# A change to a kernel

A Trainium2 kernel in raw Bass. Each change is traced through the code before it is run; then its result is given, and at the end why.

## The inputs

From the reference program:

~~~python
D_MODEL = 1024
BATCH = 1
SEQ = 512
DEPTH = 1
EXPAND = 2
D_MIX = EXPAND * D_MODEL
HEAD_DIM = 64
D_SSM = D_MIX // 2
D_ATT = D_MIX - D_SSM
H_SSM = D_SSM // HEAD_DIM
H_ATT = D_ATT // HEAD_DIM
SSM_GROUPS = 2
SSM_HPG = H_SSM // SSM_GROUPS
D_STATE = 128
CONV_K = 4
CONV_DIM = D_SSM + 2 * SSM_GROUPS * D_STATE
SSD_CHUNK = 128
DT_MIN = 0.001
DT_MAX = 0.1
ATT_BLOCK = 128
N_EXPERT_GROUPS = 4
EXPERTS_PER_GROUP = 8
N_EXPERTS = N_EXPERT_GROUPS * EXPERTS_PER_GROUP
D_EXPERT = D_MODEL // 4
TOP_K_IN_GROUP = 2
EPS = 1e-6
OFF_Z = 0
OFF_XBC = OFF_Z + D_SSM
OFF_DT = OFF_XBC + CONV_DIM
OFF_Q = OFF_DT + H_SSM
OFF_K = OFF_Q + D_ATT
OFF_V = OFF_K + D_ATT
OFF_F = OFF_V + D_ATT
IN_COLS = OFF_F + H_ATT
kernel_name = "hybrid_ssd_fox_hmoe"
_drawn_inputs = setup_inputs
def setup_inputs(seed: int = 0) -> dict:
    key = jax.random.key(seed)
    ks = jax.random.split(key, 24)
    f32 = jnp.float32
    nrm = lambda k, shp, sc: (jax.random.normal(k, shp, f32) * sc).astype(f32)
    gain = lambda k, shp: 1.0 + 0.05 * jax.random.normal(k, shp, f32)
    dt0 = jnp.exp(jax.random.uniform(ks[5], (DEPTH, H_SSM), f32, np.log(DT_MIN), np.log(DT_MAX)))
    return {
        "x": jax.random.normal(ks[0], (BATCH, SEQ, D_MODEL), f32),
        "norm_mix_w": gain(ks[1], (DEPTH, D_MODEL)),
        "w_in": nrm(ks[2], (DEPTH, D_MODEL, IN_COLS), D_MODEL ** -0.5),
        "conv_w": nrm(ks[3], (DEPTH, CONV_K, CONV_DIM), CONV_K ** -0.5),
        "conv_b": nrm(ks[4], (DEPTH, CONV_DIM), 0.01),
        "dt_bias": dt0 + jnp.log(-jnp.expm1(-dt0)),
        "a_log": jnp.log(jax.random.uniform(ks[6], (DEPTH, H_SSM), f32, 1.0, 16.0)),
        "d_skip": gain(ks[7], (DEPTH, H_SSM)),
        "ssm_norm_w": gain(ks[8], (DEPTH, D_SSM)),
        "q_norm_w": gain(ks[9], (DEPTH, HEAD_DIM)),
        "k_norm_w": gain(ks[10], (DEPTH, HEAD_DIM)),
        "fox_f_bias": 3.0 + 0.5 * jax.random.normal(ks[11], (DEPTH, H_ATT), f32),
        "att_out_norm_w": gain(ks[12], (DEPTH, D_ATT)),
        "w_out": nrm(ks[13], (DEPTH, D_MIX, D_MODEL), D_MIX ** -0.5),
        "norm_ffn_w": gain(ks[14], (DEPTH, D_MODEL)),
        "w_router_group": nrm(ks[15], (DEPTH, D_MODEL, N_EXPERT_GROUPS), D_MODEL ** -0.5),
        "b_router_group": nrm(ks[16], (DEPTH, N_EXPERT_GROUPS), 0.01),
        "w_router_expert": nrm(ks[17], (DEPTH, D_MODEL, N_EXPERTS), D_MODEL ** -0.5),
        "b_router_expert": nrm(ks[18], (DEPTH, N_EXPERTS), 0.01),
        "w_expert_gate": nrm(ks[19], (DEPTH, N_EXPERTS, D_MODEL, D_EXPERT), D_MODEL ** -0.5),
        "w_expert_up": nrm(ks[20], (DEPTH, N_EXPERTS, D_MODEL, D_EXPERT), D_MODEL ** -0.5),
        "w_expert_down": nrm(ks[21], (DEPTH, N_EXPERTS, D_EXPERT, D_MODEL), D_EXPERT ** -0.5),
    }
def setup_inputs(seed=0):
    import zlib
    import numpy as np
    out = dict(_drawn_inputs(seed))
    spreads = {}
    factors = {'conv_b': 4.764, 'b_router_group': 7.827, 'b_router_expert': 6.448}
    for name, (base, spread) in spreads.items():
        noise = np.random.default_rng([zlib.crc32(name.encode()), seed]).standard_normal(out[name].shape)
        drawn = base * np.exp(spread * noise) if base else spread * noise
        out[name] = __import__('jax').numpy.asarray(drawn.astype(out[name].dtype))
    for name, factor in factors.items():
        out[name] = (out[name] * factor).astype(out[name].dtype)
    return out
~~~

## The kernel

This version passes the check below. Parts that the changes do not touch are left out, as marked.

~~~python
from contextlib import ExitStack
import concourse.bass as bass
from concourse import mybir
ALU = mybir.AluOpType
ACT = mybir.ActivationFunctionType
AX = mybir.AxisListType.X
F32 = mybir.dt.float32
F32R = mybir.dt.float32r
BF16 = mybir.dt.bfloat16
I32 = mybir.dt.int32
P = 128
D = 1024
T = 512
TC = T // P
KC = D // P
H = 16
HD = 64
# ... lines 18 to 25 left out
NG, NEG = 4, 8
NE = NG * NEG
DE = 256
# ... lines 29 to 35 left out
RAW = 6
HL = 10
BLOCKS = ([("xbc", 2), ("xbc", 0), ("xbc", 1), ("z", 0), ("z", 1), ("q", 0), ("q", 1), ("k", 0), ("k", 1),
           ("v", 0), ("v", 1), ("so", 0), ("so", 1), ("ao", 0), ("ao", 1)])
NSLOT = len(BLOCKS) * KC
N_XBC, N_Z, N_QK, N_V, N_SO, N_AO, N_END = 0, 12, 20, 36, 44, 52, 60
FEAT = [8, 9, 10, 11, 0, 1, 2, 3, 4, 5, 6, 7]
TRANSPOSED = [n for n in range(12) if FEAT[n] < 10]
T_X, T_QK, T_SY, T_P, T_AY, T_XN, T_END = 8, 18, 34, 42, 106, 114, 122
NU = TC * H
CV_MIX, CV_SSM, CV_ATT, CV_TAP, CV_CB, CV_Q, CV_K, CV_N = 0, 8, 16, 24, 72, 84, 85, 86
def hybrid_layer(nc, x, norm_mix_w, w_in, conv_w, conv_b, dt_bias, a_log, d_skip, ssm_norm_w, q_norm_w, k_norm_w,
# ... lines 48 to 50 left out
    xn_dram = nc.dram_tensor("xn_rows", [T, D], F32).ap()
    slots_dram = nc.dram_tensor("slots", [T * NE, 4], I32).ap()
    slots_by_pos = slots_dram.rearrange("(s e) w -> s (e w)", e=NE)
    with ExitStack() as ctx:
        uid = [0]
        def sb(name, shape, dt=F32, where=ctx):
            return where.enter_context(nc.sbuf_tensor("s_" + name, shape, dt))
        def overlay(name, kbytes, *groups):
            got = {}
            for group in groups:
                with ExitStack() as inner:
                    for n, shape, dt in group:
                        got[n] = sb(n, shape, dt, inner)
            sb(name, [P, kbytes * 256])
            return got
        sems = {}
        def sem(name):
            if name not in sems:
                sems[name] = ctx.enter_context(nc.semaphore(name))
            return sems[name]
# ... lines 71 to 81 stand in the diff
        m.update(overlay("region_s", 51,
                         [("hTl", [P, KC, T], F32R), ("Btm", [P, TC, 256], F32), ("BC", [P, 4, T], F32),
                          ("up", [P, 2, T + 3], F32), ("acc", [P, 2, T], F32), ("xs", [P, 2, T], F32), ("dtfT", [32, T], F32)],
                         [("pad_s", [P, 28 * 256], F32), ("dec", [P, 2, BLK], F32), ("M", [P, 2, BLK], F32), ("Xs", [P, DS], F32),
                          ("Hst", [P, DS], F32), ("y", [P, DS], F32), ("yo", [P, BLK], F32), ("cbs", [P, 256], F32)],
                         [("gu0", [P, 2, 2, KC, DE], F32), ("dn0", [P, 2, 2, D], F32)]))
        m.update(overlay("region_t", 14,
                         [("sq", [P, BLK], F32), ("qn", [P, 2, BLK], F32), ("slot_init", [P, 512], I32),
# ... lines 90 to 100 stand in the diff
        zs = sb("zs", [P, TC, D])
        ident, tri, stri, ones = (sb(n, [P, P]) for n in ("ident", "tri", "stri", "ones"))
        ident_b, mask_ssd, mask_att = (sb(n, [P, P], BF16) for n in ("ident_b", "mask_ssd", "mask_att"))
        hsel = sb("hsel", [96, 32], BF16)
        crow = sb("crow", [96, T], BF16)
        cvec = sb("cvec", [P, CV_N])
        qkw = sb("qkw", [P, 1])
        eps = sb("eps", [P, 1])
        brow = sb("brow", [P, 32])
        alog, dskip = sb("alog", [P, H]), sb("dskip", [P, H])
        rbias = sb("rbias", [P, NG + NE])
        sp, lf, cum, tot = (sb(n, [P, TC, 32]) for n in ("sp", "lf", "cum", "tot"))
        ncum, ecum, dte, etot = (sb(n, [P, TC, H]) for n in ("ncum", "ecum", "dte", "etot"))
        ea = sb("ea", [P, H])
        ssq, rln, rx = (sb(n, [P, 4]) for n in ("ssq", "rln", "rx"))
        yss, yln, rs_s = (sb(n, [P, 4]) for n in ("yss", "yln", "rs_s"))
        ass, aln, rs_a = (sb(n, [P, 4]) for n in ("ass", "aln", "rs_a"))
        fss, fln, rf = (sb(n, [P, 4]) for n in ("fss", "fln", "rf"))
        qss, qr = (sb(n, [P, 16, 8]) for n in ("qss", "qr"))
        nmax, rsum, rinv = (sb(n, [P, NU]) for n in ("nmax", "rsum", "rinv"))
# ... lines 121 to 131 stand in the diff
        most_i = sb("most_i", [P, 1], I32)
        slots = m["slots"]
        slot = m["slot"]
        spare = sb("spare", [1, 1])
        ps = [ctx.enter_context(nc.psum_tensor(f"bank{i}", [P, 512], F32)) for i in range(8)]
        raw, wh, wl = m["raw"], m["wh"], m["wl"]
        xin, hTf, hTh, hTl = m["xin"], m["hTf"], m["hTh"], m["hTl"]
        qT, kT, X, ya = m["qT"], m["kT"], m["X"], m["ya"]
        Btm, BC, up, acc, xs = m["Btm"], m["BC"], m["up"], m["acc"], m["xs"]
        dec, M, Xs, Hst, y, yo, cbs = (m[n] for n in ("dec", "M", "Xs", "Hst", "y", "yo", "cbs"))
        Pe, PT, yTf = m["Pe"], m["PT"], m["yTf"]
# ... lines 143 to 151 stand in the diff
            return ap.unsqueeze(len(ap.shape)).broadcast_to(list(shape))
        def slot_source(i):
            kind, j = BLOCKS[i // KC]
# ... lines 155 to 160 left out
        def pass_read(eng, n):
            if n < N_Z:
                eng.wait_ge(sem("up_copied"), n + 1)
            elif n < N_QK:
                eng.wait_ge(sem("z_silu"), n - N_Z + 1)
            elif n < N_V:
                eng.wait_ge(sem("qk_scaled"), n - N_QK + 1)
            elif n < N_SO:
                eng.wait_ge(sem("v_copied"), n - N_V + 1)
            else:
                eng.wait_ge(sem("residual_added"), n - N_SO + 1)
        def slot_read(eng, i):
            b, k = divmod(i, KC)
            if k < KC - 1:
                eng.wait_ge(sem("slot_used"), b * (KC - 1) + k + 1)
            else:
                eng.wait_ge(sem("pass_done"), 4 * b + 4)
        def low_made(eng, what, i):
            eng.wait_ge(sem(f"{what}_low_{'dve' if i % 2 else 'pool'}"), i // 2 + 1)
        def low_part(eng, what, i, low, full, high):
            eng.wait_ge(sem(what + "_high"), i + 1)
# ... lines 182 to 195 left out
        def t_read(eng, i):
            if i < T_X:
                eng.wait_ge(sem("hT_scaled"), i + 1)
            elif i < T_QK:
                eng.wait_ge(sem("x_rows"), i - T_X + 1)
            elif i < T_SY:
                eng.wait_ge(sem("qkT_stored"), i - T_QK + 1)
            elif i < T_P:
                eng.wait_ge(sem("yT_scaled"), i - T_SY + 1)
            elif i < T_AY:
                pt_stored(eng, i - T_P)
# ... lines 207 to 213 stand in the diff
            return ps[2 + i % 2]
        def load_weight_slot(sp, i):
            if i >= RAW:
                low_made(sp, "w", i - RAW)
            sp.dma_start(raw[:, i % RAW, :], slot_source(i)).then_inc(sem(f"raw_in{i % RAW}"), 16)
# ... lines 219 to 222 left out
        def load_gate_up(sp, p, b, wrap=False):
            e = p % NPAIR if wrap else p
            for half in range(2):
                for which, w in ((0, w_expert_gate), (1, w_expert_up)):
                    src = w[0][bass.ds(e + half * NPAIR, 1)].rearrange("e (k p) f -> p (e k) f", p=P)
                    sp.dma_start(m[f"gu{b}"][:, half, which, :, :], src).then_inc(sem(f"gu_in{b}"), 16)
        def load_down(sp, p, b, wrap=False):
            e = p % NPAIR if wrap else p
            for half in range(2):
                src = w_expert_down[0][bass.ds(e + half * NPAIR, 1)].rearrange("e (k p) n -> p (e k) n", p=P)
                sp.dma_start(m[f"dn{b}"][:, half, :, :], src).then_inc(sem(f"dn_in{b}"), 16)
        def load_experts(sp, p, b, free, wrap=False):
# ... lines 235 to 238 left out
        def experts(eng, expert):
# ... lines 240 to 244 left out
            eng.wait_ge(sem("most_known"), 1)
# ... lines 246 to 252 left out
        def _(sp):
# ... lines 254 to 258 left out
            for i in range(N_AO // 4 * KC):
# ... lines 260 to 262 left out
            sp.dma_start(zs[:, :, :], x.rearrange("(c p) d -> p c d", p=P)).then_inc(sem("residual_in"), 16)
            for i in range(N_AO // 4 * KC, NSLOT):
                load_weight_slot(sp, i)
# ... lines 266 to 281 stand in the diff
                load_experts(sp, it * 2 + 1, 0, it * 2)
                load_experts(sp, it * 2 + 2, 1, it * 2 + 1)
            load_experts(sp, NPAIR - 1, 0, NPAIR - 2)
            sp.wait_ge(sem("most_known"), 1)
# ... lines 286 to 296 left out
        def _(pool):
            count = [0]
            def step():
                count[0] += 1
                return count[0]
            pool.memset(ones[:], 1.0).then_inc(sem("const_ones"), 1)
            pool.memset(ident[:], 0.0).then_inc(sem("pool_seq"), 1)
            pool.wait_ge(sem("pool_seq"), step())
# ... lines 305 to 312 left out
            pool.tensor_copy(ident_b[:], ident[:]).then_inc(sem("pool_seq"), 1)
            pool.wait_ge(sem("pool_seq"), step())
            pool.memset(mask_ssd[:], 0.0).then_inc(sem("pool_seq"), 1)
            pool.wait_ge(sem("pool_seq"), step())
            pool.memset(mask_att[:], 0.0).then_inc(sem("pool_seq"), 1)
            pool.wait_ge(sem("pool_seq"), step())
            pool.affine_select(out=mask_ssd[:], in_=mask_ssd[:], compare_op=ALU.is_ge, fill=MASKED, base=0,
                               pattern=[[1, P]], channel_multiplier=-1).then_inc(sem("pool_seq"), 1)
            pool.wait_ge(sem("pool_seq"), step())
            pool.affine_select(out=mask_att[:], in_=mask_att[:], compare_op=ALU.is_ge, fill=MASKED, base=0,
                               pattern=[[-1, P]], channel_multiplier=1).then_inc(sem("pool_seq"), 1)
            pool.wait_ge(sem("pool_seq"), step())
            pool.memset(hsel[:], 0.0).then_inc(sem("pool_seq"), 1)
            pool.wait_ge(sem("pool_seq"), step())
            for part in range(3):
                last = pool.affine_select(out=hsel[:], in_=hsel[:], compare_op=ALU.not_equal, fill=1.0, base=-32 * part,
                                          pattern=[[-1, 32]], channel_multiplier=1)
                if part < 2:
                    last.then_inc(sem("pool_seq"), 1)
                    pool.wait_ge(sem("pool_seq"), step())
            last.then_inc(sem("const_masks"), 1)
            pool.iota(iota[:], [[1, NE]], base=0, channel_multiplier=0, allow_small_or_imprecise_dtypes=True)\
                .then_inc(sem("pool_seq"), 1)
            pool.wait_ge(sem("pool_seq"), step())
# ... lines 337 to 342 stand in the diff
            pool.memset(init[:].rearrange("p (s w) -> p s w", w=4)[:, :, 1], NO_ROW).then_inc(sem("pool_seq"), 1)
            pool.wait_ge(sem("pool_seq"), step())
            pool.dma_start(slots_dram.rearrange("(p s) w -> p (s w)", p=P), init[:]).then_inc(sem("slots_cleared"), 16)
# ... lines 346 to 360 left out
            def gate(c):
                pool.wait_ge(sem("y_whole"), 2 * c + 2)
                pool.wait_ge(sem("z_silu"), TC + c + 1)
                pool.tensor_tensor(zs[:, c, :], y[:], zs[:, c, :], ALU.mult).then_inc(sem("gated"), 1)
# ... lines 365 to 384 left out
            pool.wait_ge(sem("payload_ready"), 1)
            for k in range(2):
                for c in range(TC):
                    pool.indirect_dma_start(
                        out=slots_dram[:, :], out_offset=bass.IndirectOffsetOnAxis(ap=dest_i[:, k, c:c + 1], axis=0),
                        in_=pay[:, k, c, :], in_offset=None).then_inc(sem("slots_moved"), 16)
            pool.wait_ge(sem("slots_moved"), 16 * (2 * TC))
            pool.wait_ge(sem("xn_out"), 16 * TC)
            def held(n):
                pool.wait_ge(sem("pool_seq"), n + count[0])
                pool.tensor_tensor(spare[0:1, 0:1], ones[0:1, 0:1], ones[0:1, 0:1], ALU.mult).then_inc(sem("pool_seq"), 1)
            def gather(p, r4, n):
# ... lines 397 to 404 left out
                pool.tensor_copy(slot[:, r4, :], slots[:, bass.ds(p, 1), :].rearrange("p a w -> p (a w)"))\
                    .then_inc(sem("pool_seq"), 1)
# ... lines 407 to 410 left out
            def gather_more(p, r4, n, row):
# ... lines 412 to 423 left out
                pool.indirect_dma_start(out=m["xg"][:, j, :], out_offset=None, in_=xn_dram[:, :],
                                        in_offset=bass.IndirectOffsetOnAxis(ap=slot[:, r4, 0:1], axis=0))\
                    .then_inc(sem(f"xg_in{j}"), 16)
            def scatter(p, r4, n):
# ... lines 428 to 431 left out
                pool.wait_ge(sem("y_scaled_dve"), p + 1)
                held(n)
# ... lines 434 to 440 stand in the diff
            pool.wait_ge(sem("slots_moved"), 16 * (2 * TC + 2))
            gather(0, 0, 0)
# ... lines 443 to 453 left out
            pool.wait_ge(sem("most_known"), 1)
# ... lines 455 to 465 left out
        def _(act):
# ... lines 467 to 471 left out
            for r, w in ((CV_Q, q_norm_w), (CV_K, k_norm_w)):
                for half in range(2):
                    act.dma_start(vecs[r:r + 1, half * HD:(half + 1) * HD], w[0:1, :]).then_inc(sem("vec_in"), 16)
# ... lines 475 to 478 left out
            act.dma_start(rbias[:, 0:NG], b_router_group[0].partition_broadcast(P)).then_inc(sem("rbias_in"), 16)
            act.dma_start(rbias[:, NG:], b_router_expert[0].partition_broadcast(P)).then_inc(sem("rbias_in"), 16)
# ... lines 481 to 494 left out
            for k in range(KC):
                act.wait_ge(sem("hT_scaled"), k + 1)
                act.activation(hTh[:, k, :], hTf[:, k, :], ACT.Copy).then_inc(sem("hT_high"), 1)
# ... lines 498 to 524 left out
                act.wait_ge(sem("pass_done"), n + 1)
# ... lines 526 to 538 left out
                act.wait_ge(sem("pass_done"), n + 1)
# ... lines 540 to 543 left out
                act.wait_ge(sem("pass_done"), N_QK + i + 1)
# ... lines 545 to 590 left out
                act.wait_ge(sem("pass_done"), n + 1)
# ... lines 592 to 600 left out
            def y_high(k, group):
                act.wait_ge(sem("yT_scaled"), group * KC + k + 1)
                if k == 0:
                    act.wait_ge(sem("pass_done"), N_SO - 1 if group == 0 else N_AO - 1 + 1)
                hi = (hTh, m["ayTh"])[group]
                act.activation(hi[:, k, :], yTf[:, k % 2, :], ACT.Copy).then_inc(sem("yT_high"), 1)
            for k in range(KC):
                y_high(k, 0)
            for n in range(N_SO, N_AO):
                act.wait_ge(sem("pass_done"), n + 1)
# ... lines 611 to 618 left out
            def pt_store(v):
                n = P * (v // H + 1)
                act.wait_ge(sem("p_transposed"), v + 1)
                if v >= 2:
                    act.wait_ge(sem("pv_done"), v - 1)
                act.activation(PT[:, v % 2, 0:n], tbank(T_P + v)[:, 0:n], ACT.Copy).then_inc(sem("pt_stored_act"), 1)
# ... lines 625 to 631 left out
            for c in range(TC):
# ... lines 633 to 635 left out
                else:
                    act.wait_ge(sem("p_transposed"), NU)
# ... lines 638 to 640 left out
            for k in range(KC):
                if k == 0:
                    act.wait_ge(sem("s_done"), NU)
                y_high(k, 1)
            for n in range(N_AO, N_AO + 4):
                act.wait_ge(sem("pass_done"), n + 1)
                highs_after(n)
            act.preload_act_table_set("natural_log")
            act.dma_start(m["wffn"][:], norm_ffn_w[0].partition_broadcast(P)).then_inc(sem("wffn_in"), 16)
            act.dma_start(wr[:, :, 0:NG], w_router_group[0].rearrange("(k p) g -> p k g", p=P)).then_inc(sem("wr_in"), 16)
            act.dma_start(wr[:, :, NG:], w_router_expert[0].rearrange("(k p) g -> p k g", p=P)).then_inc(sem("wr_in"), 16)
            for c in range(TC):
                act.wait_ge(sem("residual_added"), 12 + c + 1)
                if c:
                    act.wait_ge(sem("f_squared"), c)
                act.activation(m["xnT"][:, 0:2, :].rearrange("p k t -> p (k t)"), zs[:, c, :], ACT.Square, accum_out=fss[:, c:c + 1]).then_inc(sem("f_squared"), 1)
            act.wait_ge(sem("f_squared"), TC)
# ... lines 658 to 667 stand in the diff
            act.activation(e2, e2, ACT.Exp).then_inc(sem("pair_exp"), 1)
            def expert(p, r4, first=False):
                j = r4 % 2
# ... lines 671 to 673 left out
                act.activation(m["xgT"][:, j, 0:4, :].rearrange("p k t -> p (k t)"), ps[2][:], ACT.Copy).then_inc(sem("xgT_act"), 1)
# ... lines 675 to 677 left out
                act.activation(m["sg"][:], ps[j][:, 0:DE], ACT.Silu).then_inc(sem("gate_silu"), 1)
# ... lines 679 to 685 left out
        def _(pe):
            pe.wait_ge(sem("const_ident"), 1)
            pe.wait_ge(sem("vec_in"), 16 * 9)
            pe.transpose(ps[7][:, 0:CV_N], vecs[:], ident[0:CV_N, 0:CV_N]).then_inc(sem("cvec_done"), 1)
# ... lines 690 to 705 left out
            def one_pass(n):
# ... lines 707 to 710 left out
                if n in (N_AO, N_AO + 1):
                    pe.wait_ge(sem("ya_stored"), 6 + n - N_AO + 1)
# ... lines 713 to 732 left out
                last.then_inc(sem("pass_done"), 1)
# ... lines 734 to 747 left out
            def small_cums():
# ... lines 749 to 751 left out
                flat = lf[:].rearrange("p c h -> p (c h)")
# ... lines 753 to 891 left out
            def pv(v):
# ... lines 893 to 905 left out
                last.then_inc(sem("pv_done"), 1)
            pe.wait_ge(sem("v_copied"), 8)
            pe.wait_ge(sem("qkT_stored"), 16)
            for v in range(NU + 3):
                if v < NU:
                    scores(v)
                if 1 <= v <= NU:
# ... lines 913 to 915 left out
            pe.wait_ge(sem("ya_stored"), 8)
            for k in range(KC):
# ... lines 918 to 942 stand in the diff
                if not first or j:
                    pe.wait_ge(sem("xgT_act"), p)
                    pe.wait_ge(sem("xgT_dve"), p)
                for k in range(KC):
                    last = pe.transpose(ps[2 + k // 4][:, (k % 4) * P:(k % 4 + 1) * P], m["xg"][:, j, k * P:(k + 1) * P], ident[:])
# ... lines 948 to 982 left out
        def _(dve):
            count = [0]
            def step():
                count[0] += 1
                return count[0]
            dve.memset(eps[:], EPS).then_inc(sem("eps_set"), 1)
            dve.wait_ge(sem("eps_set"), 1)
            dve.memset(up[:, :, 0:3], 0.0).then_inc(sem("dve_seq"), 1)
            dve.wait_ge(sem("dve_seq"), step())
# ... lines 992 to 994 left out
            dve.scalar_tensor_tensor(out=qkw[:], in0=cvec[:, CV_Q:CV_Q + 1], scalar=HD ** -0.5, in1=cvec[:, CV_K:CV_K + 1],
                                     op0=ALU.mult, op1=ALU.mult).then_inc(sem("qkw_known"), 1)
# ... lines 997 to 1014 left out
                .then_inc(sem("dve_seq"), 1)
            dve.wait_ge(sem("dve_seq"), step())
            dve.tensor_scalar(u[:, :, H:], u[:, :, H:], -1.0, None, ALU.mult).then_inc(sem("dve_seq"), 1)
            dve.wait_ge(sem("dve_seq"), step())
# ... lines 1019 to 1024 left out
            dve.reciprocal(rw[:], w1[:]).then_inc(sem("dve_seq"), 1)
            dve.wait_ge(sem("dve_seq"), step())
            dve.scalar_tensor_tensor(out=cor[:], in0=w1[:], scalar=-1.0, in1=ew[:], op0=ALU.add, op1=ALU.subtract)\
                .then_inc(sem("dve_seq"), 1)
            dve.wait_ge(sem("dve_seq"), step())
            dve.tensor_tensor(cor[:], cor[:], rw[:], ALU.mult).then_inc(sem("dve_seq"), 1)
            dve.wait_ge(sem("dve_seq"), step())
            dve.wait_ge(sem("dt_ln"), 1)
            dve.tensor_tensor(sp[:], ab[:], cor[:], ALU.subtract).then_inc(sem("dve_seq"), 1)
            dve.wait_ge(sem("dve_seq"), step())
            dve.scalar_tensor_tensor(out=sp[:], in0=u[:], scalar=0.0, in1=sp[:], op0=ALU.max, op1=ALU.add)\
                .then_inc(sem("dve_seq"), 1)
            dve.wait_ge(sem("dve_seq"), step())
# ... lines 1038 to 1040 left out
                .then_inc(sem("dve_seq"), 1)
            dve.wait_ge(sem("dve_seq"), step())
# ... lines 1043 to 1045 left out
            dve.tensor_copy(cum[:], ps[7][:, 0:P].rearrange("p (c h) -> p c h", c=TC)).then_inc(sem("dve_seq"), 1)
            dve.wait_ge(sem("dve_seq"), step())
            dve.tensor_copy(tot[:], ps[7][:, P:2 * P].rearrange("p (c h) -> p c h", c=TC)).then_inc(sem("dve_seq"), 1)
            dve.wait_ge(sem("dve_seq"), step())
            for c in range(TC - 1):
                dve.tensor_tensor(cum[:, c + 1:, H:], cum[:, c + 1:, H:],
                                  tot[:, c:c + 1, H:].broadcast_to([P, TC - 1 - c, H]), ALU.add).then_inc(sem("dve_seq"), 1)
                dve.wait_ge(sem("dve_seq"), step())
            dve.tensor_scalar(cum[:, :, H:], cum[:, :, H:], -1.0, None, ALU.mult).then_inc(sem("dve_seq"), 1)
            dve.wait_ge(sem("dve_seq"), step())
            dve.tensor_scalar(ncum[:], cum[:, :, 0:H], -1.0, None, ALU.mult).then_inc(sem("dve_seq"), 1)
            dve.wait_ge(sem("dve_seq"), step())
            dve.tensor_tensor(res[:, :, 0:H], tot[:, :, 0:H], cum[:, :, 0:H], ALU.subtract).then_inc(sem("ends_known"), 1)
            dve.wait_ge(sem("ends_known"), 1)
            dve.tensor_copy(cb3[:, :, 0:32], cum[:]).then_inc(sem("dve_seq"), 1)
            dve.wait_ge(sem("dve_seq"), step())
            dve.tensor_tensor(u[:], cum[:], cb3[:, :, 0:32], ALU.subtract).then_inc(sem("dve_seq"), 1)
            dve.wait_ge(sem("dve_seq"), step())
            dve.tensor_copy(cb3[:, :, 32:64], u[:]).then_inc(sem("dve_seq"), 1)
            dve.wait_ge(sem("dve_seq"), step())
            dve.tensor_tensor(u[:], u[:], cb3[:, :, 32:64], ALU.subtract).then_inc(sem("dve_seq"), 1)
            dve.wait_ge(sem("dve_seq"), step())
# ... lines 1068 to 1084 left out
                    .then_inc(sem("dve_seq"), 1)
                dve.wait_ge(sem("dve_seq"), step())
# ... lines 1087 to 1089 left out
                        ins.then_inc(sem("dve_seq"), 1)
                        dve.wait_ge(sem("dve_seq"), step())
# ... lines 1092 to 1151 left out
                        .then_inc(sem("dve_seq"), 1)
                    dve.wait_ge(sem("dve_seq"), step())
# ... lines 1154 to 1186 left out
            def add_residual(i):
                n = N_SO + i
                dve.wait_ge(sem("pass_done"), n + 1)
# ... lines 1190 to 1205 left out
            def row_max(v):
                n = P * (v // H + 1)
                dve.wait_ge(sem("s_done"), v + 1)
                dve.tensor_reduce(nmax[:, v:v + 1], ps[4 + v % 3][:, 0:n], AX, ALU.max, negate=True).then_inc(sem("max_known"), 1)
            def pt_store(v):
                n = P * (v // H + 1)
                dve.wait_ge(sem("p_transposed"), v + 1)
                if v >= 2:
                    dve.wait_ge(sem("pv_done"), v - 1)
                dve.tensor_copy(PT[:, v % 2, 0:n], tbank(T_P + v)[:, 0:n]).then_inc(sem("pt_stored_dve"), 1)
            def ya_store(w):
                qb, g = divmod(w, 2)
                dve.wait_ge(sem("pv_done"), 8 * w + 8)
                dve.reciprocal(rinv[:, 8 * w:8 * w + 8], rsum[:, 8 * w:8 * w + 8]).then_inc(sem("dve_seq"), 1)
                dve.wait_ge(sem("dve_seq"), step())
                if w == 0:
                    dve.wait_ge(sem("pass_done"), N_AO)
                dve.tensor_tensor(heads(ya[:, qb, g * BLK:(g + 1) * BLK]), heads(ps[w % 2][:]), over(rinv[:, 8 * w:8 * w + 8], P, 8, HD),
                                  ALU.mult).then_inc(sem("ya_stored"), 1)
# ... lines 1225 to 1234 left out
            for i in range(8, 16):
                add_residual(i)
            dve.wait_ge(sem("f_rstd"), 1)
# ... lines 1238 to 1252 stand in the diff
                dve.tensor_tensor(tmp, vals, over(top, P, TC, n), ALU.is_lt).then_inc(sem("dve_seq"), 1)
                dve.wait_ge(sem("dve_seq"), step())
                dve.scalar_tensor_tensor(out=tmp, in0=tmp, scalar=float(NE), in1=iota[:, 0:n].unsqueeze(1).broadcast_to([P, TC, n]),
                                         op0=ALU.mult, op1=ALU.add).then_inc(sem("dve_seq"), 1)
                dve.wait_ge(sem("dve_seq"), step())
                dve.tensor_reduce(at, tmp, AX, ALU.min).then_inc(sem("dve_seq"), 1)
                dve.wait_ge(sem("dve_seq"), step())
            def one_hot(dst, at, n):
                dve.tensor_tensor(dst, iota[:, 0:n].unsqueeze(1).broadcast_to([P, TC, n]), over(at, P, TC, n), ALU.is_equal)\
                    .then_inc(sem("dve_seq"), 1)
                dve.wait_ge(sem("dve_seq"), step())
            groups = lg[:, :, 0:NG]
            first_max(groups, gm, gi, goh[:], NG)
# ... lines 1266 to 1280 stand in the diff
            dve.scalar_tensor_tensor(out=sel2[:], in0=oh[:], scalar=MASKED, in1=sel[:], op0=ALU.mult, op1=ALU.add)\
                .then_inc(sem("dve_seq"), 1)
# ... lines 1283 to 1351 stand in the diff
                if not first:
                    dve.wait_ge(sem("gate_up_done"), p - 1)
                dve.tensor_copy(m["xgT"][:, j, 4:8, :].rearrange("p k t -> p (k t)"), ps[3][:]).then_inc(sem("xgT_dve"), 1)
# ... lines 1355 to 1357 left out
                dve.tensor_tensor(m["hid"][:], m["sg"][:], ps[j][:, DE:], ALU.mult).then_inc(sem("hid_done"), 1)
# ... lines 1359 to 1361 left out
                dve.tensor_copy(m["hidT"][:, j, :], ps[4][:, 0:DE]).then_inc(sem("hidT_stored"), 1)
# ... lines 1363 to 1386 left out
~~~

## The check

Each version is built for the chip and then run in the instruction-level simulator with its race detector on. The run must end, and the outputs must be finite and agree with the reference within bounds. A version can fail by a data race, a semaphore race, a deadlock, NaN or inf, wrong values, a read of memory that it has not written, or a refusal by the build. The simulator fills memory that was never written with NaN and refuses most reads of bytes that still belong to an earlier tile.

## Change 1, to the kernel above

~~~diff
--- before.py
+++ after.py
@@ -71,11 +71,12 @@
         m = {}
         m.update(overlay("region_w", 52,
                          [("raw", [P, RAW, BLK], F32), ("wh", [P, HL, BLK], F32R), ("wl", [P, HL, BLK], F32R)],
-                         [("gu1", [P, 2, 2, KC, DE], F32), ("dn1", [P, 2, 2, D], F32)]))
+                         [("dn1", [P, 2, 2, D], F32), ("gu1", [P, 2, 2, KC, DE], F32)]))
         m.update(overlay("region_qk", 48,
                          [("xin", [P, TC, D], F32), ("hTf", [P, KC, T], F32)],
                          [("qT", [P, KC, T], F32), ("kT", [P, KC, T], F32), ("X", [P, TC, D], F32)],
                          [("ayTh", [P, KC, T], F32R), ("ayTl", [P, KC, T], F32R)],
+                         [("xn", [P, TC, D], F32)],
                          [("gu2", [P, 2, 2, KC, DE], F32), ("dn2", [P, 2, 2, D], F32)]))
         m.update(overlay("region_h", 16, [("hTh", [P, KC, T], F32R)], [("ya", [P, TC, D], F32)], [("xnT", [P, KC, T], F32)],
                          [("xg", [P, 2, D], F32), ("xgT", [P, 2, KC, P], F32)]))
@@ -90,11 +91,10 @@
                           ("wdtf", [P, KC, 32], F32), ("cb3", [P, TC, 96], BF16), ("vecs", [CV_N, P], F32)]
                          + [(n, [P, TC, 32], F32) for n in ("u", "ab", "ew", "w1", "rw", "cor", "res")],
                          [("Pe", [P, 3, T], F32), ("PT", [P, 2, T], F32), ("yTf", [P, 2, T], F32)],
-                         [("wffn", [P, D], F32), ("lgT", [NG + NE, T], F32), ("wr", [P, KC, NG + NE], F32), ("lg", [P, TC, NG + NE], F32),
-                          ("gsel", [P, TC, NG, NEG], F32),
-                          ("cnt", [P, NE], F32)]
+                         [("wffn", [P, D], F32), ("lgT", [P, T // 2], F32), ("wr", [P, KC, NG + NE], F32), ("lg", [P, TC, NG + NE], F32),
+                          ("gsel", [P, TC, NG, NEG], F32), ("E12", [P, 2, TC, NE], F32), ("t12", [P, 2, TC, NE], F32)]
                          + [(n, [P, TC, NEG], F32) for n in ("sel", "sel2", "oh", "t8")]
-                         + [(n, [P, TC, NE], F32) for n in ("E1", "E2", "occ", "rank", "t32", "occ_tot")],
+                         + [(n, [P, TC, NE], F32) for n in ("occ",)],
                          [("sg", [P, DE], F32), ("hid", [P, DE], F32), ("hidT", [P, 2, DE], F32), ("yrow", [P, 2, D], F32),
                           ("slots", [P, NPAIR, 4], I32), ("slot", [P, 4, 4], I32)],
                          ))
@@ -121,11 +121,11 @@
         iota = sb("iota", [P, NE])
         tok = sb("tok", [P, TC])
         lgT, wr = m["lgT"], m["wr"]
-        per_token = sb("per_token", [P, 13, TC])
-        r4a, r4b, gi, gm, zg, pg, m1, i1, m2, i2, e2, g1, g2 = (per_token[:, i, :] for i in range(13))
+        per_token = sb("per_token", [P, 11, TC])
+        inv, gi, gm, zg, pg, m1, i1, m2, i2, e2, e21 = (per_token[:, i, :] for i in range(11))
         goh, gex = sb("goh", [P, TC, NG]), sb("gex", [P, TC, NG])
         eid = sb("eid", [P, 2, TC])
-        dest = sb("dest", [P, 2, TC])
+        place = sb("place", [P, 2, TC])
         dest_i = sb("dest_i", [P, 2, TC], I32)
         pay = sb("pay", [P, 2, TC, 4], I32)
         most = sb("most", [P, 1])
@@ -143,9 +143,8 @@
         V = X
         wdtf, cb3, vecs, u, ab, ew, w1, rw, cor, res = (
             m[n] for n in ("wdtf", "cb3", "vecs", "u", "ab", "ew", "w1", "rw", "cor", "res"))
-        cnt = m["cnt"]
         lg, gsel, sel, sel2, oh, t8 = (m[n] for n in ("lg", "gsel", "sel", "sel2", "oh", "t8"))
-        E1, E2, occ, rank, t32, occ_tot = (m[n] for n in ("E1", "E2", "occ", "rank", "t32", "occ_tot"))
+        E12, t12, occ, xn = (m[n] for n in ("E12", "t12", "occ", "xn"))
         def heads(ap, n=HD):
             return ap.rearrange("p (h d) -> p h d", d=n)
         def over(ap, *shape):
@@ -207,7 +206,9 @@
             elif i < T_XN:
                 eng.wait_ge(sem("yT_scaled"), KC + i - T_AY + 1)
             else:
-                eng.wait_ge(sem("xnT_stored"), i - T_XN + 1)
+                xnT_stored(eng, i - T_XN)
+        def xnT_stored(eng, k):
+            eng.wait_ge(sem("xnT_stored_act" if k % 2 == 0 else "xnT_stored_dve"), k // 2 + 1)
         def pt_stored(eng, v):
             eng.wait_ge(sem("pt_stored_act" if v % 2 == 0 else "pt_stored_dve"), v // 2 + 1)
         def tbank(i):
@@ -266,16 +267,20 @@
             sp.wait_ge(sem("pass_done"), N_AO)
             load_gate_up(sp, 0, 0)
             load_down(sp, 0, 0)
+            sp.wait_ge(sem("pv_done"), NU)
+            load_down(sp, 2, 2)
+            sp.wait_ge(sem("pass_done"), N_AO + 4)
+            for i in range(NSLOT - RAW, NSLOT):
+                low_made(sp, "w", i)
+            load_down(sp, 1, 1)
             sp.wait_ge(sem("pass_done"), N_END)
+            load_gate_up(sp, 1, 1)
             for c in range(TC):
                 sp.wait_ge(sem("residual_added"), 12 + c + 1)
                 sp.dma_start(out[c * P:(c + 1) * P, :], zs[:, c, :]).then_inc(sem("out_stored"), 16)
-            load_gate_up(sp, 1, 1)
-            load_down(sp, 1, 1)
-            load_gate_up(sp, 2, 2)
             sp.wait_ge(sem("xn_transposed"), KC)
             sp.wait_ge(sem("xn_out"), 16 * TC)
-            load_down(sp, 2, 2)
+            load_gate_up(sp, 2, 2)
             load_experts(sp, 3, 0, 1)
             load_experts(sp, 4, 1, 2)
             with sp.Fori(2, NPAIR // 2 - 1) as it:
@@ -337,6 +342,11 @@
             pool.iota(tok[:], [[P, TC]], base=0, channel_multiplier=1, allow_small_or_imprecise_dtypes=True)\
                 .then_inc(sem("pool_seq"), 1)
             pool.wait_ge(sem("pool_seq"), step())
+            for field in (0, 1, 3):
+                for k in range(2):
+                    pool.tensor_copy(pay[:, k, :, field], tok[:]).then_inc(sem("tokens_known" if field == 3 and k else "pool_seq"), 1)
+                    if field < 3 or k == 0:
+                        pool.wait_ge(sem("pool_seq"), step())
             init = m["slot_init"]
             pool.memset(init[:], 0).then_inc(sem("pool_seq"), 1)
             pool.wait_ge(sem("pool_seq"), step())
@@ -434,7 +444,7 @@
                 pool.indirect_dma_start(out=out[:, :], out_offset=bass.IndirectOffsetOnAxis(ap=slot[:, r4, 1:2], axis=0),
                                         in_=m["yrow"][:, j, :], in_offset=None, bounds_check=T - 1, oob_is_err=False,
                                         compute_op=ALU.add).then_inc(sem(f"rows_out{j}"), 16)
-            pool.wait_ge(sem("router_read"), 1)
+            pool.wait_ge(sem("most_known"), 1)
             for half in range(2):
                 pool.dma_start(slots[half * CAP:(half + 1) * CAP, :, :].rearrange("p e w -> p (e w)"),
                                slots_by_pos[0:CAP, half * NPAIR * 4:(half + 1) * NPAIR * 4]).then_inc(sem("slots_moved"), 16)
@@ -658,10 +668,12 @@
             rstd(fss[:], fln[:], rf[:], "f", 1, D)
             for c in range(TC):
                 act.wait_ge(sem("xn_scaled"), c + 1)
-                act.dma_start(xn_dram[c * P:(c + 1) * P, :], X[:, c, :]).then_inc(sem("xn_out"), 16)
-            for k in range(KC):
+                act.dma_start(xn_dram[c * P:(c + 1) * P, :], xn[:, c, :]).then_inc(sem("xn_out"), 16)
+            for k in range(0, KC, 2):
                 act.wait_ge(sem("xn_transposed"), k + 1)
-                act.activation(m["xnT"][:, k, :], tbank(T_XN + k)[:], ACT.Copy).then_inc(sem("xnT_stored"), 1)
+                act.activation(m["xnT"][:, k, :], tbank(T_XN + k)[:], ACT.Copy).then_inc(sem("xnT_stored_act"), 1)
+            act.wait_ge(sem("router_done"), 1)
+            act.activation(lgT[HD:HD + NG + NE, :], ps[4][HD:HD + NG + NE, 0:T // 2], ACT.Copy).then_inc(sem("logits_copied"), 1)
             act.wait_ge(sem("group_shifted"), 1)
             act.activation(gex[:], gex[:], ACT.Exp).then_inc(sem("group_exp"), 1)
             act.wait_ge(sem("pair_diff"), 1)
@@ -918,25 +930,38 @@
                 y_transpose(k, 1)
             for n in range(N_AO, N_END):
                 one_pass(n)
-            for k in range(KC):
-                t_read(pe, T_XN + k - 2)
-                for c in range(TC):
-                    pe.wait_ge(sem("xn_scaled"), c + 1)
-                    last = pe.transpose(tbank(T_XN + k)[:, c * P:(c + 1) * P], X[:, c, k * P:(k + 1) * P], ident[:])
-                last.then_inc(sem("xn_transposed"), 1)
+            def router(k):
+                xnT_stored(pe, k)
+                for half in range(2):
+                    last = pe.matmul(ps[4][half * HD:half * HD + NG + NE, 0:T // 2], wr[:, k, :],
+                                     m["xnT"][:, k, half * T // 2:(half + 1) * T // 2], start=(k == 0), stop=(k == KC - 1))
+                return last
             pe.wait_ge(sem("wr_in"), 16 * 2)
-            for k in range(KC):
-                pe.wait_ge(sem("xnT_stored"), k + 1)
-                last = pe.matmul(ps[4][0:NG + NE, :], wr[:, k, :], m["xnT"][:, k, :], start=(k == 0), stop=(k == KC - 1))
+            for k in range(KC + 2):
+                if k < KC:
+                    t_read(pe, T_XN + k - 2)
+                    for c in range(TC):
+                        pe.wait_ge(sem("xn_scaled"), c + 1)
+                        last = pe.transpose(tbank(T_XN + k)[:, c * P:(c + 1) * P], xn[:, c, k * P:(k + 1) * P], ident[:])
+                    last.then_inc(sem("xn_transposed"), 1)
+                if k >= 2:
+                    last = router(k - 2)
             last.then_inc(sem("router_done"), 1)
-            pe.wait_ge(sem("logits_copied"), 1)
+            pe.wait_ge(sem("logits_copied"), 2)
             for c in range(TC):
-                last = pe.transpose(ps[5][:, c * 36:(c + 1) * 36], lgT[:, c * P:(c + 1) * P], ident[0:36, 0:36])
+                r = slice(c // 2 * HD, c // 2 * HD + NG + NE)
+                last = pe.transpose(ps[5 + c // 2][:, c % 2 * 36:(c % 2 + 1) * 36], lgT[r, c % 2 * P:(c % 2 + 1) * P], ident[r, r])
             last.then_inc(sem("router_rows"), 1)
             pe.wait_ge(sem("occupied"), 1)
             flat = occ[:].rearrange("p c e -> p (c e)")
-            pe.matmul(ps[7][:, 0:P], stri[:], flat, start=True, stop=True)
-            pe.matmul(ps[7][:, P:2 * P], ones[:], flat, start=True, stop=True).then_inc(sem("ranks_done"), 1)
+            last = pe.matmul(ps[7][:, 0:P], stri[:], flat, start=True, stop=True)
+            for c in range(1, TC):
+                last = pe.matmul(ps[7][:, c * NE:P], ones[:], flat[:, 0:P - c * NE], start=False, stop=True,
+                                 skip_group_check=True)
+            last.then_inc(sem("ranks_done"), 1)
+            for c in range(TC):
+                last = pe.matmul(ps[6][:, 0:NE], ones[:], occ[:, c, :], start=(c == 0), stop=(c == TC - 1))
+            last.then_inc(sem("ranks_done"), 1)
             def expert(p, r4, first=False):
                 j = r4 % 2
                 pe.wait_ge(sem(f"xg_in{j}"), (p - j) * 8 + 16)
@@ -1238,15 +1263,20 @@
             dve.wait_ge(sem("wffn_in"), 16)
             dve.wait_ge(sem("residual_added"), 16)
             for c in range(TC):
-                dve.scalar_tensor_tensor(out=X[:, c, :], in0=zs[:, c, :], scalar=rf[:, c:c + 1], in1=m["wffn"][:], op0=ALU.mult,
+                dve.scalar_tensor_tensor(out=xn[:, c, :], in0=zs[:, c, :], scalar=rf[:, c:c + 1], in1=m["wffn"][:], op0=ALU.mult,
                                          op1=ALU.mult).then_inc(sem("xn_scaled"), 1)
+            for k in range(1, KC, 2):
+                dve.wait_ge(sem("xn_transposed"), k + 1)
+                dve.tensor_copy(m["xnT"][:, k, :], tbank(T_XN + k)[:]).then_inc(sem("xnT_stored_dve"), 1)
             dve.wait_ge(sem("router_done"), 1)
-            dve.tensor_copy(lgT[:], ps[4][0:NG + NE, :]).then_inc(sem("logits_copied"), 1)
+            dve.tensor_copy(lgT[0:NG + NE, :], ps[4][0:NG + NE, 0:T // 2]).then_inc(sem("logits_copied"), 1)
             dve.wait_ge(sem("router_rows"), 1)
             dve.wait_ge(sem("rbias_in"), 16 * 2)
-            dve.tensor_tensor(lg[:], ps[5][:, 0:TC * 36].rearrange("p (c e) -> p c e", c=TC),
-                              rbias[:].unsqueeze(1).broadcast_to([P, TC, 36]), ALU.add).then_inc(sem("dve_seq"), 1)
-            dve.wait_ge(sem("dve_seq"), step())
+            for half in range(2):
+                dve.tensor_tensor(lg[:, 2 * half:2 * half + 2, :], ps[5 + half][:, 0:2 * 36].rearrange("p (c e) -> p c e", c=2),
+                                  rbias[:].unsqueeze(1).broadcast_to([P, 2, 36]), ALU.add).then_inc(sem("dve_seq"), 1)
+                last = step()
+            dve.wait_ge(sem("dve_seq"), last)
             def first_max(vals, top, at, tmp, n):
                 dve.tensor_reduce(top, vals, AX, ALU.max).then_inc(sem("dve_seq"), 1)
                 dve.wait_ge(sem("dve_seq"), step())
@@ -1266,15 +1296,10 @@
             dve.tensor_tensor(gex[:], groups, over(gm, P, TC, NG), ALU.subtract).then_inc(sem("group_shifted"), 1)
             dve.wait_ge(sem("group_shifted"), 1)
             one_hot(goh[:], gi, NG)
-            for g in range(NG):
-                dve.tensor_tensor(gsel[:, :, g, :], lg[:, :, NG + g * NEG:NG + (g + 1) * NEG],
-                                  goh[:, :, g:g + 1].broadcast_to([P, TC, NEG]), ALU.mult).then_inc(sem("dve_seq"), 1)
-                dve.wait_ge(sem("dve_seq"), step())
-            dve.tensor_tensor(gsel[:, :, 0, :], gsel[:, :, 0, :], gsel[:, :, 1, :], ALU.add).then_inc(sem("dve_seq"), 1)
-            dve.wait_ge(sem("dve_seq"), step())
-            dve.tensor_tensor(gsel[:, :, 2, :], gsel[:, :, 2, :], gsel[:, :, 3, :], ALU.add).then_inc(sem("dve_seq"), 1)
-            dve.wait_ge(sem("dve_seq"), step())
-            dve.tensor_tensor(sel[:], gsel[:, :, 0, :], gsel[:, :, 2, :], ALU.add).then_inc(sem("dve_seq"), 1)
+            dve.tensor_tensor(gsel[:], lg[:, :, NG:].rearrange("p c (g e) -> p c g e", g=NG), over(goh[:], P, TC, NG, NEG), ALU.mult)\
+                .then_inc(sem("dve_seq"), 1)
+            dve.wait_ge(sem("dve_seq"), step())
+            dve.tensor_reduce(sel[:], gsel[:].rearrange("p c g e -> p c e g"), AX, ALU.add).then_inc(sem("dve_seq"), 1)
             dve.wait_ge(sem("dve_seq"), step())
             first_max(sel[:], m1, i1, t8[:], NEG)
             one_hot(oh[:], i1, NEG)
@@ -1283,69 +1308,44 @@
             dve.wait_ge(sem("dve_seq"), step())
             first_max(sel2[:], m2, i2, t8[:], NEG)
             dve.tensor_tensor(e2, m2, m1, ALU.subtract).then_inc(sem("pair_diff"), 1)
-            dve.wait_ge(sem("pair_diff"), 1)
             for k, at in ((0, i1), (1, i2)):
                 dve.scalar_tensor_tensor(out=eid[:, k, :], in0=gi, scalar=float(NEG), in1=at, op0=ALU.mult, op1=ALU.add)\
                     .then_inc(sem("dve_seq"), 1)
-                dve.wait_ge(sem("dve_seq"), step())
-            one_hot(E1[:], eid[:, 0, :], NE)
-            one_hot(E2[:], eid[:, 1, :], NE)
-            dve.tensor_tensor(occ[:], E1[:], E2[:], ALU.add).then_inc(sem("occupied"), 1)
-            dve.wait_ge(sem("occupied"), 1)
+                last = step()
+            dve.wait_ge(sem("dve_seq"), last)
+            dve.tensor_tensor(E12[:].rearrange("p k c e -> p (k c) e"), iota[:].unsqueeze(1).broadcast_to([P, 2 * TC, NE]),
+                              over(eid[:].rearrange("p k c -> p (k c)"), P, 2 * TC, NE), ALU.is_equal).then_inc(sem("dve_seq"), 1)
+            dve.wait_ge(sem("dve_seq"), step())
+            dve.tensor_tensor(occ[:], E12[:, 0], E12[:, 1], ALU.add).then_inc(sem("occupied"), 1)
             dve.wait_ge(sem("group_exp"), 1)
             dve.tensor_reduce(zg, gex[:], AX, ALU.add).then_inc(sem("dve_seq"), 1)
             dve.wait_ge(sem("dve_seq"), step())
             dve.reciprocal(pg, zg).then_inc(sem("dve_seq"), 1)
-            dve.wait_ge(sem("dve_seq"), step())
             dve.wait_ge(sem("pair_exp"), 1)
-            dve.tensor_scalar(g2, e2, 1.0, None, ALU.add).then_inc(sem("dve_seq"), 1)
-            dve.wait_ge(sem("dve_seq"), step())
-            dve.reciprocal(r4a, g2).then_inc(sem("dve_seq"), 1)
-            dve.wait_ge(sem("dve_seq"), step())
-            dve.tensor_tensor(g1, r4a, pg, ALU.mult).then_inc(sem("dve_seq"), 1)
-            dve.wait_ge(sem("dve_seq"), step())
-            dve.tensor_tensor(g2, e2, g1, ALU.mult).then_inc(sem("dve_seq"), 1)
+            dve.tensor_scalar(e21, e2, 1.0, None, ALU.add).then_inc(sem("dve_seq"), 1)
+            step()
+            dve.wait_ge(sem("dve_seq"), step())
+            dve.reciprocal(inv, e21).then_inc(sem("dve_seq"), 1)
+            dve.wait_ge(sem("dve_seq"), step())
+            gates = pay[:, :, :, 2].bitcast(F32)
+            dve.wait_ge(sem("tokens_known"), 1)
+            dve.tensor_tensor(gates[:, 0, :], inv, pg, ALU.mult).then_inc(sem("dve_seq"), 1)
+            dve.wait_ge(sem("dve_seq"), step())
+            dve.tensor_tensor(gates[:, 1, :], e2, gates[:, 0, :], ALU.mult).then_inc(sem("dve_seq"), 1)
             dve.wait_ge(sem("dve_seq"), step())
             dve.wait_ge(sem("ranks_done"), 1)
-            dve.tensor_copy(rank[:], ps[7][:, 0:P].rearrange("p (c e) -> p c e", c=TC)).then_inc(sem("dve_seq"), 1)
-            dve.wait_ge(sem("dve_seq"), step())
-            dve.tensor_copy(occ_tot[:], ps[7][:, P:2 * P].rearrange("p (c e) -> p c e", c=TC)).then_inc(sem("dve_seq"), 1)
-            dve.wait_ge(sem("dve_seq"), step())
-            for c in range(TC - 1):
-                dve.tensor_tensor(rank[:, c + 1:, :], rank[:, c + 1:, :], occ_tot[:, c:c + 1, :].broadcast_to([P, TC - 1 - c, NE]),
-                                  ALU.add).then_inc(sem("dve_seq"), 1)
-                dve.wait_ge(sem("dve_seq"), step())
-            dve.tensor_tensor(cnt[:], occ_tot[:, 0, :], occ_tot[:, 1, :], ALU.add).then_inc(sem("dve_seq"), 1)
-            dve.wait_ge(sem("dve_seq"), step())
-            dve.tensor_tensor(cnt[:], cnt[:], occ_tot[:, 2, :], ALU.add).then_inc(sem("dve_seq"), 1)
-            dve.wait_ge(sem("dve_seq"), step())
-            dve.tensor_tensor(cnt[:], cnt[:], occ_tot[:, 3, :], ALU.add).then_inc(sem("dve_seq"), 1)
-            dve.wait_ge(sem("dve_seq"), step())
-            dve.tensor_reduce(most[:], cnt[:], AX, ALU.max).then_inc(sem("dve_seq"), 1)
-            dve.wait_ge(sem("dve_seq"), step())
+            dve.tensor_tensor(t12[:], E12[:], ps[7][:, 0:P].rearrange("p (c e) -> p c e", c=TC).unsqueeze(1)
+                              .broadcast_to([P, 2, TC, NE]), ALU.mult).then_inc(sem("dve_seq"), 1)
+            dve.wait_ge(sem("dve_seq"), step())
+            dve.tensor_reduce(place[:], t12[:], AX, ALU.add).then_inc(sem("dve_seq"), 1)
+            dve.wait_ge(sem("dve_seq"), step())
+            dve.scalar_tensor_tensor(out=dest_i[:], in0=place[:], scalar=float(NE), in1=eid[:], op0=ALU.mult, op1=ALU.add)\
+                .then_inc(sem("payload_ready"), 1)
+            dve.wait_ge(sem("ranks_done"), 2)
+            dve.tensor_reduce(most[:], ps[6][:, 0:NE], AX, ALU.max).then_inc(sem("dve_seq"), 1)
+            dve.wait_ge(sem("dve_seq"), step())
+            dve.wait_ge(sem("payload_ready"), 1)
             dve.tensor_copy(most_i[:], most[:]).then_inc(sem("most_known"), 1)
-            for k, E, g in ((0, E1, g1), (1, E2, g2)):
-                dve.tensor_tensor(t32[:], E[:], rank[:], ALU.mult).then_inc(sem("dve_seq"), 1)
-                dve.wait_ge(sem("dve_seq"), step())
-                dve.tensor_reduce(r4b, t32[:], AX, ALU.add).then_inc(sem("dve_seq"), 1)
-                dve.wait_ge(sem("dve_seq"), step())
-                dve.scalar_tensor_tensor(out=dest[:, k, :], in0=r4b, scalar=float(NE), in1=eid[:, k, :], op0=ALU.mult, op1=ALU.add)\
-                    .then_inc(sem("dve_seq"), 1)
-                dve.wait_ge(sem("dve_seq"), step())
-                dve.tensor_copy(dest_i[:, k, :], dest[:, k, :]).then_inc(sem("dve_seq"), 1)
-                dve.wait_ge(sem("dve_seq"), step())
-                dve.tensor_copy(pay[:, k, :, 0], tok[:]).then_inc(sem("dve_seq"), 1)
-                dve.wait_ge(sem("dve_seq"), step())
-                dve.tensor_copy(pay[:, k, :, 1], tok[:]).then_inc(sem("dve_seq"), 1)
-                dve.wait_ge(sem("dve_seq"), step())
-                dve.tensor_copy(pay[:, k, :, 2].bitcast(F32), g).then_inc(sem("dve_seq"), 1)
-                dve.wait_ge(sem("dve_seq"), step())
-                dve.tensor_copy(pay[:, k, :, 3], tok[:]).then_inc(sem("dve_seq"), 1)
-                dve.wait_ge(sem("dve_seq"), step())
-            dve.tensor_copy(r4a, r4b).then_inc(sem("payload_ready"), 1)
-            dve.wait_ge(sem("payload_ready"), 1)
-            dve.wait_ge(sem("xnT_stored"), KC)
-            dve.tensor_copy(r4a, r4b).then_inc(sem("router_read"), 1)
             def expert(p, r4, first=False):
                 j = r4 % 2
                 dve.wait_ge(sem("xg_transposed"), p + 1)
~~~

### Trace

1. The diff, in order:
 - region_w: dn1 now comes before gu1.
 - region_qk: new view xn [P,4,1024] at byte 0.
 - region_t router group: lgT becomes [128,256]. E12 and t12 are added. cnt, E1, E2, rank, t32 and occ_tot go.
 - per_token has 11 rows; place replaces dest.
 - xnT_stored is split into act and dve semaphores by parity of k.
 - sp: dn2, dn1 and gu1 load earlier; gu2 loads after xn_out.
 - pool: fills pay fields 0, 1, 3 early (tokens_known). Its wait on router_read becomes most_known.
 - act: sends xn to DRAM, copies even xnT chunks, copies lgT[64:100].
 - pe: the router uses two column halves in bank 4, interleaved with transposes. Row transposes go to banks 5 and 6. Ranks accumulate in bank 7 and counts in bank 6.
 - dve: odd xnT copies, fused selection, gates written straight into pay, dest_i in one instruction, most last.

2. Does the early dn1 load hit live weights? raw is 6*2 KiB = bytes 0-12K, wh slots are 2 KiB from 12K, and wl starts at 32K. dn1 is 0-16K: all of raw plus wh slots 0 and 1. With HL=10 and NSLOT=120, the last users of those wh slots are i=110 and 111, in block 13. Passes 52 to 55 use block 13, and sp waits `pass_done >= N_AO + 4` = 56. raw's last contents, i=114..119, are covered by `low_made(sp, "w", i)`; low_part itself waits for `_high` at i+1, so the high read is over as well. gu1 at 16K-48K waits for pass_done 60. Closed.

3. dn2 is bytes 32K-48K of region_qk, the place of X and V. The last V reads are the pv matmuls, and sp waits `pv_done >= NU` (64). X used to hold xn, but xn is now at 0-16K, so dn2 does not meet it. xn overlays ayTh, which passes up to 59 read; dve writes xn only after `residual_added >= 16`, which follows pass_done 60. gu2 at 0-32K waits for xn_transposed 8 and xn_out 64, so both readers of xn are finished. All weight slot loads are issued before these waits, so sp blocks nobody who must feed it.

4. Region_t bytes: wffn 0-4096, lgT to 5120, wr to 6272, lg to 6848, gsel to 7360, E12 to 8384, t12 to 9408, four small ones to 9920, occ to 10432. The budget is 14336. wr now touches the end of Pe (6144) and the start of PT. act issues its DMA after pass_done 56, and PE ran all attention before pass 52. p_transposed 64 has also been waited for. occ overlaps the start of yTf, whose readers precede the passes. slots begins at 1024+1024+2048+8192 = 12288, clear of this group.

5. Transposes by hand. T_XN=114, so k even uses bank 2 and k odd bank 3. k=0 and 1 wait on yT_scaled. k=2 waits `xnT_stored_act >= 1`, transposes into bank 2, then runs router(0). k=5 waits `xnT_stored_dve >= 2` (chunk 3), then router(3). k=8 and 9 run only router(6) and router(7). act waits xn_transposed 1,3,5,7 and dve 2,4,6,8. Neither copy depends on the other engine's later work, so no cycle. `router_done` sits on router(7), the last matmul. The Trainium skill's TensorE page says matmuls complete in program order, so it covers both halves.

6. Two groups are open at once in bank 4. Does the second start wipe the first? Half 0 writes partitions 0-35, quadrants 0 and 1. Half 1 writes 64-99, quadrants 2 and 3. By the skill's PSUM page a first matmul clears only the bank times the quadrants written, and column tiles may share a bank. So k=0's second start leaves half 0 alone. The 36-column output based at 64 fits a 64-wide tile.

7. act reads ps[4][64:100] while dve reads ps[4][0:36], with nothing ordering them. Is that a bank conflict? The PSUM page states collisions per bank and quadrant, and measures different quadrants as clean. Sets {0,1} and {2,3} are disjoint; the lgT destinations are disjoint partitions. logits_copied gets one increment from each and PE waits for 2, so only both satisfy it. This closes by the hardware rule, though a checker that is coarser than quadrants would object.

8. Row transposes: c=0,1 take lgT[0:36] into bank 5; c=2,3 take lgT[64:100] with ident[64:100,64:100] into bank 6. The two row tiles write different banks. Token chunk 3 is half 1, columns 128-255, matching tokens 384-511. dve adds bias from each bank into lg[:, 0:2] and lg[:, 2:4]; waiting for the second step value covers both.

9. Selection: gsel has c, g, e as three free dimensions and goh is broadcast along e. The view "p c e g" reduces g and yields [P,4,8] into sel; three terms are zero, so the value is exact. E12 covers 8 by 32 from eid as [P,8]; the wait on `last` covers both eid writes. pair_diff lost its own wait, but the next instructions read gi, i1 and i2 and never e2; e2 is next read after pair_exp.

10. Ranks: the stri matmul starts all 128 columns. c=1 adds flat[:,0:96] at 32, c=2 adds flat[:,0:64] at 64, c=3 adds flat[:,0:32] at 96. Chunk 3 thus gets occ 2, 1 and 0, chunk 1 gets occ 0. Bits are set by the first matmul, so start=False adds. ranks_done 1 follows. Bank 6 then sums four occ chunks, giving the old cnt, after dve's lg read ended, since occupied is later. dve reads bank 7 meanwhile, a different bank.

11. Weights: reciprocal pg and e21 each increment; `step()` and the wait on the next value count two, covering pg. gates row 0 = inv*pg and row 1 = e2*row 0, as before. The t12 product has one PSUM input. dest_i = place*32+eid, small exact integers.

12. pay: pool makes six copies, five on pool_seq with five steps and the sixth on tokens_known. Each copy waits for the previous one, so tokens_known covers all. Who orders the last copy with the scatter DMA? dve waits tokens_known before payload_ready, which pool awaits. All four fields are written.

13. Removing router_read: pool now starts slots and xg after most_known. That increment follows ranks_done 2, hence every router matmul and every xnT_stored wait in PE. `dve.wait_ge(sem("payload_ready"), 1)` comes before it, as does the wait for ranks_done 2, so t12, E12 and occ are no longer read when yrow is written. Any other wait on the old names would lie in left-out lines.

14. No fault found. The riskiest new access is the simultaneous act and dve read of bank 4, closed by the disjoint quadrants of [0:36] and [64:100]. Second is the early dn1 load, closed by pass_done 56 plus the low_made waits. The forecast is a pass.

Verdict before the run: it passes the check (chance of passing: 82 in 100).

### Result

The version passed the check.

## Why change 1 passed

A near version failed with a data race:

~~~text
PsumBankConflict: PSUM bank conflict (core 0): PE WRITE(bank5) and the earlier PE WRITE(bank5) both use PSUM bank 5, partitions 0-31, and nothing orders them: the earlier instruction is PE instruction #2433 and engine PE is only synchronized with PE instructions through #2431. PSUM collision: two Tensor Engine matmuls from different row tiles (stationary operands at SBUF partitions 0 and 64, tiling mode 64x128) write the same PSUM bank quadrant (partitions 0-127 and 0-127) without ordering. The PE array runs different row tiles of one tiling mode concurrently; on trn2 this is NRT error 1004 (PSUM_COLLISION) at 4 or more fp32 columns per matmul and silently wrong sums at 1-2 columns.
[cut]
~~~

From that version to this one:

~~~diff
--- before.py
+++ after.py
@@ -951,11 +951,11 @@
             for c in range(TC):
                 r = slice(c // 2 * HD, c // 2 * HD + NG + NE)
-                last = pe.transpose(ps[5][:, c * 36:(c + 1) * 36], lgT[r, c % 2 * P:(c % 2 + 1) * P], ident[r, r])
+                last = pe.transpose(ps[5 + c // 2][:, c % 2 * 36:(c % 2 + 1) * 36], lgT[r, c % 2 * P:(c % 2 + 1) * P], ident[r, r])
             last.then_inc(sem("router_rows"), 1)
             pe.wait_ge(sem("occupied"), 1)
             flat = occ[:].rearrange("p c e -> p (c e)")
-            last = pe.matmul(ps[7][:, 0:P], stri[:], flat, start=True, stop=False)
+            last = pe.matmul(ps[7][:, 0:P], stri[:], flat, start=True, stop=True)
             for c in range(1, TC):
-                last = pe.matmul(ps[7][:, c * NE:P], ones[:], flat[:, 0:P - c * NE], start=False, stop=(c == TC - 1),
+                last = pe.matmul(ps[7][:, c * NE:P], ones[:], flat[:, 0:P - c * NE], start=False, stop=True,
                                  skip_group_check=True)
             last.then_inc(sem("ranks_done"), 1)
@@ -1273,7 +1273,9 @@
             dve.wait_ge(sem("router_rows"), 1)
             dve.wait_ge(sem("rbias_in"), 16 * 2)
-            dve.tensor_tensor(lg[:], ps[5][:, 0:TC * 36].rearrange("p (c e) -> p c e", c=TC),
-                              rbias[:].unsqueeze(1).broadcast_to([P, TC, 36]), ALU.add).then_inc(sem("dve_seq"), 1)
-            dve.wait_ge(sem("dve_seq"), step())
+            for half in range(2):
+                dve.tensor_tensor(lg[:, 2 * half:2 * half + 2, :], ps[5 + half][:, 0:2 * 36].rearrange("p (c e) -> p c e", c=2),
+                                  rbias[:].unsqueeze(1).broadcast_to([P, 2, 36]), ALU.add).then_inc(sem("dve_seq"), 1)
+                last = step()
+            dve.wait_ge(sem("dve_seq"), last)
             def first_max(vals, top, at, tmp, n):
                 dve.tensor_reduce(top, vals, AX, ALU.max).then_inc(sem("dve_seq"), 1)
~~~

The tightest place is the transpose of the router logits back to rows. `lgT` now holds the two token halves at partitions 0 and 64, so `lgT[r, ...]` with `ident[r, r]` puts the transposes for c=0,1 and those for c=2,3 on different row tiles of the PE array. No wait stands between them. The line that keeps this right is `ps[5 + c // 2][:, c % 2 * 36:(c % 2 + 1) * 36]`, which gives each row tile its own bank, 5 or 6, with the bias add split to read `ps[5 + half]`.

The near version wrote all four into `ps[5]` at disjoint columns. Its message names two PE writes to bank 5 with stationary operands at SBUF partitions 0 and 64. The rule is in the message and in the Trainium skill's PSUM page: different row tiles may not write one bank at the same time, and disjoint columns do not help. Before the change all four used `ident[0:36, 0:36]` from partition 0, one row tile, so one bank was safe.

The near version also differed in the `stop` flags of the rank matmuls; its run stopped at the bank conflict and says nothing about them.

The trace in hindsight. The forecast was right. Step 8 decided it: "The two row tiles write different banks." Step 14 ranks another place riskiest, the act and dve reads of bank 4, and leaves the row tiles out, though the near version failed there. Step 7's doubt about a checker "coarser than quadrants" is settled for the simulator only; the PSUM page reports different quadrants of one bank clean on trn2. Step 5 cites in-order completion without separating row tiles, yet both halves in bank 4 contract over all 128 partitions of `wr`, so they differ in column tile only. Step 2 leans partly on left-out lines for which pass reads which weight slot, and step 13 leaves other waits on old names to left-out lines.

To carry over. When a change moves some PE operands of fewer than 64 partitions to start partition 64, check that matmuls or transposes from different row tiles of one tiling mode, with no wait or explicit drain between them, do not write the same PSUM bank quadrant; disjoint columns are not enough.
